# A change to a kernel

A Trainium2 kernel in Tile. Each change is traced through the code before it is run; then its result is given, and at the end why.

## The inputs

From the reference program:

~~~python
D_MODEL = 1024
BATCH = 1
SEQ = 1024
DEPTH = 2
CTX_LEN = 256
GRID_W = 64
N_MIXERS = 3
ROPE_BASE = 10000.0
EPS = 1e-6
BLOCK = 128
A_HEADS = 16
A_KV_HEADS = 4
A_GROUP = A_HEADS // A_KV_HEADS
A_HEAD_DIM = D_MODEL // A_HEADS
A_WIDTH = A_HEADS * A_HEAD_DIM
A_KV_WIDTH = A_KV_HEADS * A_HEAD_DIM
A_IN = 2 * A_WIDTH + 2 * A_KV_WIDTH
WINDOW = 128
B_HEADS = 16
B_NOPE = 64
B_ROPE = 32
B_V = 64
B_Q_LORA = D_MODEL // 2
B_KV_LORA = D_MODEL // 4
B_WIDTH = B_HEADS * B_V
B_IN = B_Q_LORA + B_KV_LORA + B_ROPE + B_WIDTH
C_INNER = 2 * D_MODEL
C_HEAD_DIM = 64
C_HEADS = C_INNER // C_HEAD_DIM
C_GROUPS = 4
C_HPG = C_HEADS // C_GROUPS
C_STATE = 128
C_CONV_K = 3
C_CHUNK = 128
C_CONV_DIM = C_INNER + 2 * C_GROUPS * C_STATE
C_IN = C_INNER + C_CONV_DIM + 2 * C_HEADS
DT_MIN = 1e-3
DT_MAX = 1e-1
kernel_name = "hybrid_interleaved_swa_mla_ssd_prefix_ctx"
F32 = jnp.float32
_drawn_inputs = setup_inputs
def setup_inputs(seed: int = 0) -> dict:
    key = jax.random.key(seed)
    ks = iter(jax.random.split(key, 40))
    def nrm(shape, scale):
        return jax.random.normal(next(ks), shape, jnp.float32) * scale
    def gain(shape):
        return 1.0 + nrm(shape, 0.05)
    D = D_MODEL
    n_a, n_b, n_c = (len(range(k, DEPTH, N_MIXERS)) for k in range(N_MIXERS))
    dt_cols = jnp.where(jnp.arange(C_IN) >= C_INNER + C_CONV_DIM, 0.1, 1.0).astype(jnp.float32)
    dt0 = jnp.exp(jax.random.uniform(next(ks), (n_c, 2, C_HEADS), jnp.float32, math.log(DT_MIN), math.log(DT_MAX)))
    a_init = jax.random.uniform(next(ks), (n_c, 2, C_HEADS), jnp.float32, 1.0, 16.0)
    return {
        "x": nrm((BATCH, SEQ, D), 1.0),
        "c": nrm((BATCH, D), 1.0),
        "ctx": nrm((BATCH, CTX_LEN, D), 1.0),
        "c_ctx": nrm((D,), 1.0),
        "ada_w": nrm((DEPTH, D, 3 * D), 0.5 * D ** -0.5),
        "ada_b": nrm((DEPTH, 3 * D), 0.02),
        "norm_g": gain((DEPTH, D)),
        "final_g": gain((D,)),
        "a_w_in": nrm((n_a, D, A_IN), D ** -0.5),
        "a_sink": nrm((n_a, A_HEADS), 1.0),
        "a_w_out": nrm((n_a, A_WIDTH, D), A_WIDTH ** -0.5),
        "b_w_in": nrm((n_b, D, B_IN), D ** -0.5),
        "b_q_norm": gain((n_b, B_Q_LORA)),
        "b_w_uq": nrm((n_b, B_Q_LORA, B_HEADS * (B_NOPE + B_ROPE)), B_Q_LORA ** -0.5),
        "b_kv_norm": gain((n_b, B_KV_LORA)),
        "b_w_ukv": nrm((n_b, B_KV_LORA, B_HEADS * (B_NOPE + B_V)), B_KV_LORA ** -0.5),
        "b_w_out": nrm((n_b, B_WIDTH, D), B_WIDTH ** -0.5),
        "c_w_in": nrm((n_c, D, C_IN), D ** -0.5) * dt_cols,
        "c_conv_w": nrm((n_c, C_CONV_K, C_CONV_DIM), C_CONV_K ** -0.5),
        "c_conv_b": nrm((n_c, C_CONV_DIM), 0.02),
        "c_dt_bias": dt0 + jnp.log(-jnp.expm1(-dt0)),
        "c_a_log": jnp.log(a_init),
        "c_d": 1.0 + nrm((n_c, C_HEADS), 0.1),
        "c_norm": gain((n_c, C_INNER)),
        "c_w_out": nrm((n_c, C_INNER, D), C_INNER ** -0.5),
    }
def setup_inputs(seed=0):
    import zlib
    import numpy as np
    out = dict(_drawn_inputs(seed))
    spreads = {}
    factors = {'ctx': 4.702,
     'ada_b': 8.0,
     'norm_g': 8.0,
     'a_sink': 8.0,
     'b_q_norm': 8.0,
     'b_w_uq': 4.357,
     'b_kv_norm': 8.0}
    for name, (base, spread) in spreads.items():
        noise = np.random.default_rng([zlib.crc32(name.encode()), seed]).standard_normal(out[name].shape)
        drawn = base * np.exp(spread * noise) if base else spread * noise
        out[name] = __import__('jax').numpy.asarray(drawn.astype(out[name].dtype))
    for name, factor in factors.items():
        out[name] = (out[name] * factor).astype(out[name].dtype)
    return out
~~~

## The kernel

This version passes the check below. Parts that the changes do not touch are left out, as marked.

~~~python
from contextlib import ExitStack
import numpy as np
import concourse.bass as bass
import concourse.tile as tile
from concourse import mybir
from concourse._compat import with_exitstack
F32 = mybir.dt.float32
F32R = mybir.dt.float32r
BF16 = mybir.dt.bfloat16
AF = mybir.ActivationFunctionType
ALU = mybir.AluOpType
AX = mybir.AxisListType
PSUM = bass.MemoryType.PSUM
DRAM = bass.MemoryType.DRAM
D = 1024
SEQ = 1024
CTX = 256
TOK = SEQ + CTX
NT = TOK // 128
NP = TOK // 256
EPS = 1e-6
KB = 256
R_KB = 152
F_KB = 52
NEG = -1e30
A_SCALE = 64 ** -0.5
B_SCALE = 96 ** -0.5
class Ring:
    def __init__(self, arena, offs_kb, words):
        self.bufs = [arena[:, int(o * KB) : int(o * KB) + words] for o in offs_kb]
        self.i = 0
    def next(self):
        b = self.bufs[self.i % len(self.bufs)]
        self.i += 1
        return b
def shp(ap, *dims):
    n = 1
    for d in dims:
        n *= d
    ap = ap[:, 0:n]
    if len(dims) == 1:
        return ap
    names = "abcdefg"[: len(dims)]
    kw = {c: d for c, d in zip(names[1:], dims[1:])}
    return ap.rearrange("p (" + " ".join(names) + ") -> p " + " ".join(names), **kw)
@with_exitstack
def kernel_body(ctx: ExitStack, tc: tile.TileContext, t, out, dbg=None):
    nc = tc.nc
    dbg = dbg or {}
    cpool = ctx.enter_context(tc.tile_pool(name="cpool", bufs=1))
    dpool = ctx.enter_context(tc.tile_pool(name="dpool", bufs=1, space=DRAM))
    ppool = ctx.enter_context(tc.tile_pool(name="ppool", bufs=1, space=PSUM))
    PB = ppool.tile([128, 8, 512], F32, name="PB")
    R = cpool.tile([128, R_KB * KB], F32R, name="arena_r")
    F = cpool.tile([128, F_KB * KB], F32, name="arena_f")
    ident = cpool.tile([128, 128], F32, name="ident")
    small = cpool.tile([128, 512], F32, name="small")
    krF = cpool.tile([128, NT, 32], F32, name="krF")
    q0_d = dpool.tile([TOK, D], F32, name="q0_d")
    g0_d = dpool.tile([8, 128, TOK], F32, name="g0_d")
    x1_d = dpool.tile([TOK, D], F32, name="x1_d")
    q1_d = dpool.tile([SEQ, 16 * 96], F32, name="q1_d")
    g1_d = dpool.tile([8, 128, SEQ], F32, name="g1_d")
    og_d = dpool.tile([8, 128, SEQ], F32, name="og_d")
    gate_d = dpool.tile([2, 2, D], F32, name="gate_d")
    load = nc.sync.dma_start
    load2 = nc.scalar.dma_start
    def r_at(kb, *dims):
        n = int(np.prod(dims))
        return shp(R[:, int(kb * KB) : int(kb * KB) + n], *dims)
    def f_at(kb, *dims):
        n = int(np.prod(dims))
        return shp(F[:, int(kb * KB) : int(kb * KB) + n], *dims)
    _so = [0]
    def sm(n):
        o = _so[0]
        _so[0] += n
        assert _so[0] <= 512
        return small[:, o : o + n]
    class Banks:
        def __init__(self, *banks):
            self.banks = banks
            self.i = 0
        def __call__(self):
            b = self.banks[self.i % len(self.banks)]
            self.i += 1
            if isinstance(b, int):
                return PB[:, b, :]
            return PB[:, b[0] : b[0] + 2, :].rearrange("p a b -> p (a b)")
    pss = Banks(0, 1, 2, 3, 4, 5)
    pst = Banks(6, 7)
    def split(hi, lo, src, lo_eng=None):
        nc.scalar.copy(hi, src)
        (lo_eng or nc.vector).tensor_sub(lo, src, hi.bitcast(F32))
    def mm3(o, a, b, first, last):
        (ah, al), (bh, bl) = a, b
        nc.tensor.matmul(o, ah, bh, start=first, stop=False)
        nc.tensor.matmul(o, al, bh, start=False, stop=False)
        nc.tensor.matmul(o, ah, bl, start=False, stop=last)
    cc = sm(16)
    load(out=cc, in_=t["cc"])
    sc = sm(16)
    nc.vector.memset(sc, 0.0)
    nc.scalar.activation(sc, sc, AF.Silu)
    nc.scalar.activation(sc, cc, AF.Silu)
    sc = shp(sc, 8, 2)
    sel = shp(sm(4), 2, 2)
    nc.vector.memset(sel, 0.0)
    for i in range(2):
        nc.vector.memset(sel[:, i, i : i + 1], 1.0)
    mhalf = sm(1)
    nc.vector.memset(mhalf, -0.5)
    adab = shp(sm(48), 2, 24)
    ng = shp(sm(16), 2, 8)
    sink8 = sm(16)
    def load_small():
        load2(out=ident, in_=t["ident"])
        load2(out=adab, in_=t["adab_col"].rearrange("p (l j) -> p l j", l=2))
        load2(out=ng, in_=t["norm_g_col"].rearrange("p (l j) -> p l j", l=2))
        load2(out=sink8, in_=t["a_sink"].partition_broadcast(128))
        nc.vector.tensor_scalar_mul(sink8, sink8, 1.0 / A_SCALE)
    class AdaLN:
        def __init__(self, layer):
            self.layer = layer
            self.A = shp(sm(16), 8, 2)
            self.B = shp(sm(16), 8, 2)
        def product(self, cb, stage, res):
            ps = pss()
            for k in range(0, 8, 2):
                w = shp(stage.next(), 2, 512)
                src = t["ada_w"][self.layer, k * 128 : k * 128 + 256, cb * 512 : cb * 512 + 512]
                src = src.rearrange("(k p) n -> p k n", p=128)
                if k == 0 and cb == 2:
                    for i in range(2):
                        load(out=w[:, i, :], in_=src[:, i, :])
                else:
                    load(out=w, in_=src)
# ... lines 138 to 140 left out
            yield
        def product_vec(self, cb, stage, acc, res):
            nw = 1 if self.layer == 1 and cb >= 4 else 2
            accs = [acc.next() for _ in range(nw)]
# ... lines 145 to 156 left out
            res.append(ps)
        def half(self, what, prod, tmp):
            l = self.layer
            rows = []
# ... lines 161 to 178 left out
        def gate(self, cb, prod, tmp):
            l = self.layer
            res = []
            yield from prod(cb, res)
            ps = res[0]
            m = tmp.next()
            load2(out=m[0:2], in_=t["ada_b"][l, cb * 512 : cb * 512 + 512].partition_broadcast(2))
            nc.vector.tensor_add(m[0:2], ps[0:2], m[0:2])
            load2(out=gate_d[l, :, (cb - 4) * 512 : (cb - 4) * 512 + 512], in_=m[0:2])
    def build_x(p, src, xr, xtr, junk):
        xt = shp(xtr.next(), 8, 256)
        for j in range(2):
# ... lines 191 to 197 left out
            for q in range(2):
                ps = shp(pst(), 4, 128)
                for c in range(4):
                    nc.tensor.transpose(ps[:, c, :], x[:, (4 * q + c) * 128 : (4 * q + c + 1) * 128], ident)
                nc.scalar.copy(xt[:, 4 * q : 4 * q + 4, j * 128 : j * 128 + 128], ps)
        return xt
    def build_h(p, xt, hT, A, B, fast=False):
        w = 1 if p == 0 else 0
        for k in range(8):
            nc.vector.tensor_scalar(xt[:, k, :], xt[:, k, :], A[:, k, w : w + 1], B[:, k, w : w + 1], ALU.mult, ALU.add)
            if k % 2:
                hi = hT[:, 0, k - 1 : k + 1, :]
                nc.scalar.copy(hi, xt[:, k - 1 : k + 1, :])
                eng = nc.vector if fast or k % 4 == 1 else nc.gpsimd
                eng.tensor_sub(hT[:, 1, k - 1 : k + 1, :], xt[:, k - 1 : k + 1, :], hi.bitcast(F32))
    class SmallRing:
        def __init__(self, n, w):
            self.t = shp(sm(n * w), n, w)
            self.n = n
            self.i = 0
        def __call__(self):
            b = self.t[:, self.i % self.n, :]
            self.i += 1
            return b
    sm_ring = SmallRing(24, 4)
    sm_ring8 = SmallRing(6, 8)
    sm_ring12 = SmallRing(6, 12)
    def load_w(dst, src, stage, nk, n, lo_eng=None, col0=0):
        per = max(1, 512 // n)
        for k in range(0, nk, per):
            st = shp(stage.next(), per, n)
            load(out=st, in_=src[k * 128 : (k + per) * 128, col0 : col0 + n].rearrange("(k p) n -> p k n", p=128))
            split(dst[:, 0, k : k + per, :], dst[:, 1, k : k + per, :], st, lo_eng or nc.gpsimd)
    def rope(o, u, cos, sin, nh, dim, tmp):
        hf = dim // 4
        nc.vector.tensor_mul(o, u, cos.unsqueeze(1).to_broadcast([128, nh, dim]))
        uv = u.rearrange("p h (a b c) -> p h a b c", a=2, b=2)
        sv = sin.rearrange("p (a b c) -> p a b c", a=2, b=2)
        tv = tmp.rearrange("p h (a b c) -> p h a b c", a=2, b=2)
        for b in range(2):
            nc.vector.tensor_mul(
                tv[:, :, :, b, :],
                uv[:, :, :, 1 - b, :],
                sv[:, :, b, :].unsqueeze(1).to_broadcast([128, nh, 2, hf]),
            )
        nc.gpsimd.tensor_add(o, o, tmp)
    hT = [r_at(16 * p, 2, 8, 256) for p in range(NP)]
    wst = [80, 96]
    kT = r_at(112, 4, TOK)
    V = r_at(132, NT, 4, 128)
    cosa = f_at(0, 8, 64)
# ... lines 249 to 257 left out
    def src0(i):
        if i < 2:
            return t["ctx"][i * 128 : i * 128 + 128, :]
        return t["x"][(i - 2) * 128 : (i - 1) * 128, :]
    w_in = t["a_w_in"]
    blocks = [1280, 1024, 0, 256, 512, 768, 1536, 1792, 2048, 2304]
    wt = {}
    def fetch(bi, eng=None):
        wt[bi] = r_at(wst[bi % 2], 2, 8, 256)
        load_w(wt[bi], w_in, stg, 8, 256, lo_eng=eng, col0=blocks[bi])
# ... lines 268 to 273 left out
    for _ in s1:
        pass
    fetch(0, nc.vector)
    for _ in ada0.half(0, prod0, mtmp):
# ... lines 278 to 281 left out
    def ada_vec():
        stage = Ring(F, [14, 16, 18, 20], 512)
        acc = Ring(F, [22, 24, 26, 28], 512)
        tmp = Ring(F, [30, 32], 512)
        for cb in (4, 5):
            yield from ada0.gate(cb, lambda c, res: ada0.product_vec(c, stage, acc, res), tmp)
        vec = lambda c, res: ada1.product_vec(c, stage, acc, res)
        for what in (1, 0):
            yield from ada1.half(what, vec, tmp)
        for cb in (4, 5):
            yield from ada1.gate(cb, vec, tmp)
    ada_steps = ada_vec()
    def proj_a(bi, p):
        c0 = blocks[bi]
        W = wt[bi]
# ... lines 297 to 337 left out
        def rest():
            for ti, kk in kks:
                pt = shp(pst(), 4, 128)
                for hh in range(4):
                    nc.tensor.transpose(pt[:, hh, :], kk[:, hh].rearrange("p b c -> p (b c)"), ident)
                nc.scalar.copy(kT[:, :, ti * 128 : ti * 128 + 128], pt)
# ... lines 344 to 350 left out
    rbr = Ring(F, [42, 47], 256)
    or1, or2, rtr = (Ring(F, [o], 256) for o in (43, 44, 45))
    Pr = Ring(F, [14 + 2.5 * i for i in range(8)], 640)
# ... lines 354 to 358 left out
    qtr = Ring(R, [80, 84], 1024)
# ... lines 360 to 363 left out
    psv = Banks(5)
    def load_wo(Wo, src, ring, engs):
        i = 0
        for k in range(8):
            for c in range(2):
                st = ring.next()
                load(out=st, in_=src[k * 128 : k * 128 + 128, c * 512 : c * 512 + 512])
                cs = slice(c * 512, c * 512 + 512)
                split(Wo[k][:, 0, cs], Wo[k][:, 1, cs], st, engs[i % len(engs)])
                i += 1
    class UnitA:
        def __init__(self, ti, g):
            self.ti, self.g = ti, g
            self.isx = ti >= 2
            self.k0, self.k1 = max(2, ti - 1), min(NT - 1, ti + 1)
            self.nloc = (self.k1 - self.k0 + 1) if self.isx else 0
            self.chunks = (list(range(self.k0, self.k1 + 1)) if self.isx else []) + [0, 1]
            self.m = len(self.chunks)
            self.nk = self.m * 128
            self.Ps = []
            self.PT = {}
        def prep(self):
            ti, g = self.ti, self.g
            qd = shp(qr.next(), 4, 2, 64)
            for b in range(2):
                load(
                    out=qd[:, :, b, :],
                    in_=q0_d[ti * 128 : ti * 128 + 128, g * 256 : g * 256 + 256].rearrange("p (h d) -> p h d", h=4),
                )
            self.gt = shp(gr.next(), 2, 128)
            load(out=self.gt, in_=g0_d[2 * g : 2 * g + 2, :, ti * 128 : ti * 128 + 128].rearrange("c p n -> p c n"))
            pq = shp(pst3(), 4, 128)
            for h in range(4):
                nc.tensor.transpose(pq[:, h, :], qd[:, h].rearrange("p b c -> p (b c)"), ident)
            self.qT = shp(qtr.next(), 2, 4, 128)
            split(self.qT[:, 0], self.qT[:, 1], pq)
            self.mx, self.nm, self.den, self.esk = sm_ring(), sm_ring(), sm_ring(), sm_ring()
        def score(self, h):
            g, qT = self.g, self.qT
            P = Pr.next()
            self.Ps.append(P)
            sk = sink8[:, 4 * g + h : 4 * g + h + 1]
            nl = self.nloc * 128
            parts = [(nl, 256, 0, 0)]
            if nl:
                parts.append((0, nl, self.k0 * 128, (self.k0 - (self.ti - 1)) * 128))
            mx = None
            for i, (po, n, ko, mo) in enumerate(parts):
                S = pss3()[:, 0:n]
                nc.tensor.matmul(S, qT[:, 0, h, :], kT[:, g, ko : ko + n], start=True, stop=False)
                nc.tensor.matmul(S, qT[:, 1, h, :], kT[:, g, ko : ko + n], start=False, stop=True)
                prev = sk if mx is None else mx
                mx = (self.mx if i == 0 else self.esk)[:, h : h + 1]
                o, mk = P[:, po : po + n], mask[:, mo : mo + n]
                if i == 0:
                    mk = zeros
                nc.vector.tensor_tensor_reduce(o, S, mk, 1.0, prev, ALU.add, ALU.max, mx)
            nm = self.nm[:, h : h + 1]
            nc.vector.tensor_scalar_mul(nm, mx, -A_SCALE)
            nc.scalar.activation(
                P[:, 0 : self.nk], P[:, 0 : self.nk], AF.Exp, bias=nm, scale=A_SCALE, accum_out=self.den[:, h : h + 1]
            )
        def post(self):
            g, esk = self.g, self.esk
            nc.vector.scalar_tensor_tensor(esk, sink8[:, 4 * g : 4 * g + 4], A_SCALE, self.nm, ALU.mult, ALU.add)
            nc.scalar.activation(esk, esk, AF.Exp)
        def post2(self):
            den = self.den
            nc.vector.tensor_add(den, den, self.esk)
            nc.vector.reciprocal(den, den)
            self.rb = rbr.next()
            nc.vector.tensor_copy(shp(self.rb, 4, 64), den.unsqueeze(2).to_broadcast([128, 4, 64]))
        def T(self, ci):
            pt = shp(pst3(), 4, 128)
            for h in range(4):
                nc.tensor.transpose(pt[:, h, :], self.Ps[h][:, ci * 128 : ci * 128 + 128], ident)
            PT = shp(ptr.next(), 2, 512)
            split(shp(PT[:, 0], 4, 128), shp(PT[:, 1], 4, 128), pt)
            self.PT[ci] = PT
        def PV(self, ci):
            if ci == 0:
                self.pv = psv()
            PT = self.PT.pop(ci)
            for s in range(2):
                nc.tensor.matmul(
                    self.pv, V[:, self.chunks[ci], self.g, :], PT[:, s],
                    start=ci == 0 and s == 0, stop=ci == self.m - 1 and s == 1,
                )
        def fin(self, og):
            self.og = og
            pvv = self.pv.rearrange("p (j e q) -> p j e q", j=2, e=2)
            o, o2 = shp(or1.next(), 2, 128), shp(or2.next(), 2, 128)
            for e, a, b in ((0, 0, 64), (1, 64, 0)):
                nc.scalar.copy(o[a : a + 64], pvv[b : b + 64, :, e, :])
                nc.scalar.copy(o2[a : a + 64], pvv[a : a + 64, :, e, :])
            self.o, self.o2 = o, o2
        def fin2(self, fast=False):
            g, og = self.g, self.og
            o, o2 = self.o, self.o2
            rt = shp(pst3(), 4, 128)
            for j in range(2):
                nc.tensor.transpose(rt[:, j, :], self.rb[:, j * 128 : j * 128 + 128], ident)
            rs = shp(rtr.next(), 2, 128)
            nc.scalar.copy(rs, rt[:, 0:2, :])
            eng = nc.vector if fast else nc.gpsimd
            eng.tensor_add(o, o, o2)
            eng.tensor_mul(rs, rs, self.gt)
            eng.tensor_mul(o, o, rs)
            hi = og[:, 0, 2 * g : 2 * g + 2, :]
            eng.tensor_copy(hi, o)
            eng.tensor_sub(og[:, 1, 2 * g : 2 * g + 2, :], o, hi.bitcast(F32))
    def outproj(ti, og, last=False):
        x = xr0.next()
        load(out=x, in_=src0(ti))
        gate = gx if ti >= 2 else gc
        cs = [slice(c * 512, c * 512 + 512) for c in range(2)]
# ... lines 480 to 494 left out
        load(out=x1_d[ti * 128 : ti * 128 + 128, :], in_=x)
    units = [UnitA(ti, g) for ti in (2, 0, 3, 1, 4, 5, 6, 7, 8, 9) for g in range(4)]
# ... lines 497 to 525 left out
    tq = iter([(u, c) for u in units for c in range(u.m)])
    def next_T():
        n = next(tq, None)
        if n:
            n[0].T(n[1])
    for _ in range(2):
# ... lines 532 to 535 left out
    for ui, u in enumerate(units):
# ... lines 537 to 540 left out
        nu = units[ui + 1] if ui + 1 < len(units) else None
        nnu = units[ui + 2] if ui + 2 < len(units) else None
# ... lines 543 to 590 left out
    def src1(i):
        return x1_d[i * 128 : i * 128 + 128, :]
# ... lines 593 to 596 left out
    wt1 = {}
    def fetch1(bi, eng=None):
        kind, c0, n = blocks1[bi]
        nk = 4 if kind == "uq" else 8
        wt1[bi] = r_at(wst1[bi % 2], 2, nk, n)
        load_w(wt1[bi], t["b_w_uq"] if kind == "uq" else w_in1, stg, nk, n, lo_eng=eng, col0=c0)
    def rstd(ps, n, st):
        nc.scalar.activation(junk[:, 0:n], ps, AF.Square, accum_out=st[:, 0:1])
        nc.gpsimd.tensor_scalar(st[:, 1:2], st[:, 0:1], 1.0 / n, EPS, ALU.mult, ALU.add)
        nc.gpsimd.tensor_tensor(st[:, 2:3], st[:, 1:2], mhalf, ALU.pow)
        return st[:, 2:3]
    fetch1(0, nc.vector)
    xts = {0: build_x(0, src1, xr, xtr, junk)}
    build_h(0, xts.pop(0), hT1[0], ada1.A, ada1.B, fast=True)
    xts[1] = build_x(1, src1, xr, xtr, junk)
    build_h(1, xts.pop(1), hT1[1], ada1.A, ada1.B, fast=True)
    load2(out=cosb, in_=t["cos_b"].rearrange("p (t d) -> p t d", t=8))
    load2(out=sinb, in_=t["sin_b"].rearrange("p (t d) -> p t d", t=8))
    for _ in last_outproj:
# ... lines 616 to 621 left out
    def flush(n=0):
        while len(pend) > n:
            pend.pop(0)()
    def kv_tile(ti):
        p, j = ti // 2, ti % 2
        W = wt1[0]
# ... lines 628 to 646 left out
        def rest():
            pt = pst()
            for c in range(2):
                nc.tensor.transpose(pt[:, c * 128 : c * 128 + 128], e[:, c * 128 : c * 128 + 128], ident)
            ts = slice(ti * 128, ti * 128 + 128)
            split(ckvT[:, 0, :, ts], ckvT[:, 1, :, ts], shp(pt[:, 0:256], 2, 128))
# ... lines 653 to 667 left out
        def rest():
            pt = shp(pst(), 4, 128)
            for c in range(4):
                nc.tensor.transpose(pt[:, c, :], e[:, c * 128 : c * 128 + 128], ident)
            ts = slice(ti * 128, ti * 128 + 128)
            split(cqT[0][:, :, ts], cqT[1][:, :, ts], pt)
        pend.append(rest)
    def uq_tile(bi, ti):
        c0 = blocks1[bi][1]
        W = wt1[bi]
        ts = slice(ti * 128, ti * 128 + 128)
# ... lines 679 to 686 left out
        load(out=q1_d[ts, c0 : c0 + 384].rearrange("p (h d) -> p h d", h=4), in_=e)
    def g_tile(bi, p):
        c0 = blocks1[bi][1]
        W = wt1[bi]
        ps = PB[:, 5, :] if bi >= 9 and p == 4 else pss()
        for j in range(2):
            for k in range(8):
                mm3(
                    ps[:, j * 256 : j * 256 + 256],
                    [W[:, s, k, j * 128 : j * 128 + 128] for s in range(2)],
                    [hT1[p][:, s, k, :] for s in range(2)],
                    k == 0, k == 7,
                )
        gg = ev.next()
        nc.scalar.activation(gg, ps, AF.Silu)
        ch = (c0 - 800) // 128
        load(out=g1_d[ch : ch + 2, :, (p - 1) * 256 : p * 256].rearrange("c p n -> p c n"), in_=shp(gg, 2, 256))
    for ti in range(NT):
# ... lines 705 to 711 left out
    for ti in range(8):
# ... lines 713 to 719 left out
        for ti in range(8):
            uq_tile(bi, ti)
        fetch1(bi + 2)
    for k in range(2):
        for c in range(4):
            st = stg.next()[:, 0:512]
            load(out=st, in_=t["b_w_ukv"][k * 128 : k * 128 + 128, c * 512 : c * 512 + 512])
            dst = ukK if c < 2 else ukV
            cs = slice((c % 2) * 512, (c % 2) * 512 + 512)
            split(dst[:, 0, k, cs], dst[:, 1, k, cs], st, nc.gpsimd)
    for bi in (7, 8):
        for p in range(1, NP):
# ... lines 732 to 736 left out
    ]
    kTb = [r_at(o, 2, TOK) for o in (0, 16, 26)]
    qtr = Ring(R, [10, 36, 40], 1024)
    ptr = Ring(R, [44, 48, 52, 56], 1024)
    Pr = Ring(F, [14, 19, 24, 36, 0, 5, 29, 47], 1280)
    qlr = Ring(F, [41], 1536)
    glr = Ring(F, [10], 512)
    otr = Ring(F, [12], 512)
    rbr = Ring(F, [34, 35], 256)
    KEYB = ((0, 512), (512, 512), (1024, 256))
    pss4 = Banks(0, 1, 2, 3)
    pst4 = Banks(4, 6, 7)
    psv = Banks(5)
    def make_kr(bufs):
        for c0, cn in ((0, 4), (4, 4), (8, 2)):
            pt = pst4()
            for c in range(cn):
                nc.tensor.transpose(pt[0:32, c * 128 : c * 128 + 128], krF[:, c0 + c, :], ident)
            for i in bufs:
                kt = kTb[i]
                ts = slice(c0 * 128, (c0 + cn) * 128)
                split(kt[64:96, 0, ts], kt[64:96, 1, ts], pt[0:32, 0 : cn * 128])
    def make_V(quad):
        Vq = Vb[quad % 2]
        for tp in range(NP):
            ps = pst4()
            for j in range(2):
                ti = 2 * tp + j
                for k in range(2):
                    mm3(
                        ps[:, j * 256 : j * 256 + 256],
                        [ckvT[:, s, k, ti * 128 : ti * 128 + 128] for s in range(2)],
                        [ukV[:, s, k, quad * 256 : quad * 256 + 256] for s in range(2)],
                        k == 0, k == 1,
                    )
            for j in range(2):
                u = shp(ps[:, j * 256 : j * 256 + 256], 4, 64)
                split(Vq[2 * tp + j][:, :, 0:64], Vq[2 * tp + j][:, :, 64:128], u)
            yield
    def make_K(pair):
        for n0, n in ((0, 512), (512, 512), (1024, 256)):
            ps = pst4()
            for k in range(2):
                mm3(
                    ps[:, 0:n],
                    [ukK[:, s, k, pair * 128 : pair * 128 + 128] for s in range(2)],
                    [ckvT[:, s, k, n0 : n0 + n] for s in range(2)],
                    k == 0, k == 1,
                )
            for e in range(2):
                kt = kTb[(2 * pair + e) % 3]
                split(kt[0:64, 0, n0 : n0 + n], kt[0:64, 1, n0 : n0 + n], ps[64 * e : 64 * e + 64, 0:n])
            yield
    WoB = [r_at(o, 2, 1024) for o in (134, 142, 114, 122, 64, 72, 80, 88)]
    class UnitB:
        def __init__(self, i):
            self.i = i
            self.pair, self.half, self.e = i // 4, i // 2 % 2, i % 2
            self.h = 2 * self.pair + self.e
            self.Ps = []
            self.PT = {}
        def prep(self):
            pair, half, e = self.pair, self.half, self.e
            if half == 0 and e == 0:
                UnitB.ql = shp(qlr.next(), 8, 192)
                load(out=UnitB.ql, in_=q1_d[:, pair * 192 : pair * 192 + 192].rearrange("(t p) d -> p t d", p=128))
            pq = pst4()
            for b in range(4):
                nc.tensor.transpose(
                    pq[0:96, b * 128 : b * 128 + 128], UnitB.ql[:, half * 4 + b, e * 96 : e * 96 + 96], ident
                )
            self.qT = shp(qtr.next(), 2, 512)
            split(self.qT[0:96, 0], self.qT[0:96, 1], pq[0:96])
            self.den = shp(sm_ring12(), 4, 3)
        def score(self, b):
            kt = kTb[self.h % 3]
            q = [self.qT[0:96, s, b * 128 : b * 128 + 128] for s in range(2)]
            P = Pr.next()
            self.Ps.append(P)
            mx = sm_ring()
            Ss = []
            for i, (n0, n) in enumerate(KEYB):
                S = pss4()[:, 0:n]
                Ss.append(S)
                mm3(S, q, [kt[0:96, s, n0 : n0 + n] for s in range(2)], True, True)
                nc.vector.reduce_max(mx[:, i : i + 1], S, AX.X)
            nc.vector.reduce_max(mx[:, 3:4], mx[:, 0:3], AX.X, negate=True)
            for i, (n0, n) in enumerate(KEYB):
                nc.scalar.activation(
                    P[:, n0 : n0 + n], Ss[i], AF.Exp, bias=mx[:, 3:4], accum_out=self.den[:, b, i : i + 1]
                )
            if b == 3:
                if self.e == 0:
                    UnitB.rec = sm_ring8()
                self.rec = UnitB.rec
                r = self.rec[:, self.e * 4 : self.e * 4 + 4]
                nc.vector.reduce_sum(r, self.den, AX.X)
                nc.vector.reciprocal(r, r)
        def T(self, c):
            pt = pst4()
            for b in range(4):
                nc.tensor.transpose(pt[:, b * 128 : b * 128 + 128], self.Ps[b][:, c * 128 : c * 128 + 128], ident)
            PT = shp(ptr.next(), 2, 512)
            split(PT[:, 0], PT[:, 1], pt)
            self.PT[c] = PT
        def PV(self, c):
            if c == 0:
                self.pv = psv()
            PT = self.PT.pop(c)
            Vq = Vb[(self.pair // 2) % 2]
            for s in range(2):
                nc.tensor.matmul(
                    self.pv, Vq[c][:, 2 * (self.pair % 2) + self.e, :], PT[:, s],
                    start=c == 0 and s == 0, stop=c == NT - 1 and s == 1,
                )
        def fin(self):
            if self.e == 0:
                UnitB.o = otr.next()
                UnitB.gt = glr.next()
                load(out=UnitB.gt, in_=g1_d[self.pair, :, self.half * 512 : self.half * 512 + 512])
            o, gt, pv = UnitB.o, UnitB.gt, self.pv
            a, b2 = (slice(0, 64), slice(64, 128)) if self.e == 0 else (slice(64, 128), slice(0, 64))
            nc.scalar.copy(o[a], pv[b2])
            nc.vector.tensor_add(o[a], pv[a], o[a])
            if self.e == 0:
                return
            rec = self.rec.rearrange("p (e b) -> p b e", e=2).unsqueeze(3)
            rt = pst4()
            for b in range(0, 4, 2):
                rb = shp(rbr.next(), 2, 2, 64)
                nc.gpsimd.tensor_copy(rb, rec[:, b : b + 2].to_broadcast([128, 2, 2, 64]))
                for i in range(2):
                    o1 = (b + i) * 128
                    nc.tensor.transpose(rt[:, o1 : o1 + 128], rb[:, i].rearrange("p e d -> p (e d)"), ident)
            nc.vector.tensor_mul(gt, gt, rt)
            nc.gpsimd.tensor_mul(gt, o, gt)
            load(out=og_d[self.pair, :, self.half * 512 : self.half * 512 + 512], in_=gt)
    gx1 = f_at(14, 1024)
    fg = f_at(18, 1024)
    ogl = Ring(F, [22], 1024)
    yr = Ring(F, [26, 36], 512)
    xr1 = Ring(F, [38, 42, 47], 1024)
    junk1 = f_at(28, 256).bitcast(BF16)
    ogr1 = Ring(R, [0, 26], 2048)
    pso1 = Banks(0, 1, 2, 3)
    def out_tiles():
        load2(out=gx1, in_=gate_d[1, 0, :].partition_broadcast(128))
        load2(out=fg, in_=t["final_g"].partition_broadcast(128))
        for ti in range(8):
            ts = slice(ti * 128, ti * 128 + 128)
            o = shp(ogl.next(), 8, 128)
            load(out=o, in_=og_d[:, :, ts].rearrange("c p n -> p c n"))
            og = shp(ogr1.next(), 2, 8, 128)
            split(og[:, 0], og[:, 1], o)
            x = xr1.next()
            load(out=x, in_=x1_d[256 + ti * 128 : 384 + ti * 128, :])
            st = sm_ring()
            for c in range(2):
                cs = slice(c * 512, c * 512 + 512)
                ps = pso1()
                for k in range(8):
                    mm3(ps, [og[:, s, k, :] for s in range(2)], [WoB[k][:, s, cs] for s in range(2)], k == 0, k == 7)
                    if k % 4 == 3:
                        yield
                y = yr.next()
                nc.vector.tensor_mul(y, ps, gx1[:, cs])
                nc.vector.tensor_add(x[:, cs], x[:, cs], y)
                nc.scalar.activation(junk1, x[:, cs], AF.Square, accum_out=st[:, c : c + 1])
            nc.gpsimd.tensor_add(st[:, 2:3], st[:, 0:1], st[:, 1:2])
            nc.gpsimd.tensor_scalar(st[:, 2:3], st[:, 2:3], 1.0 / D, EPS, ALU.mult, ALU.add)
            nc.gpsimd.tensor_tensor(st[:, 3:4], st[:, 2:3], mhalf, ALU.pow)
            for c in range(2):
                cs = slice(c * 512, c * 512 + 512)
                nc.vector.scalar_tensor_tensor(x[:, cs], x[:, cs], st[:, 3:4], fg[:, cs], ALU.mult, ALU.mult)
                load(out=out[ts, cs], in_=x[:, cs])
    NU = 32
    units = [UnitB(i) for i in range(NU)]
    vk = make_V(0)
    for p in range(1, NP):
        if p == 4:
            next(vk, None)
            make_kr((0, 1))
            for _ in make_K(0):
                pass
            units[0].prep()
        g_tile(9, p)
        if p == 3:
            next(vk)
            next(vk)
        if p == 4:
            next(vk)
            next(vk)
            next(vk, None)
            for b in range(4):
                units[0].score(b)
        g_tile(10, p)
    make_kr((2,))
    units[1].prep()
    units[1].score(0)
    LAG = 2
    SCORE_AT = (0, 3, 5)
    ts = [(u, c) for u in units for c in range(NT)]
    tq = iter(ts)
    def next_T():
        n = next(tq, None)
        if n:
            n[0].T(n[1])
    for _ in range(LAG):
        next_T()
    out_fill = out_tiles()
    for ui, u in enumerate(units):
        nu = units[ui + 1] if ui + 1 < NU else None
        nnu = units[ui + 2] if ui + 2 < NU else None
        fill = iter(())
        if ui % 4 == 2 and u.pair < 7:
            fill = make_K(u.pair + 1)
        if ui % 8 in (4, 5) and u.pair < 7:
            if ui % 8 == 4:
                vfill = make_V(u.pair // 2 + 1)
            fill = vfill
        for c in range(NT):
            if nu and c in SCORE_AT:
                nu.score(SCORE_AT.index(c) + 1)
            if c == 4 and nnu:
                nnu.prep()
            next_T()
            u.PV(c)
            if c == NT - LAG and nnu:
                nnu.score(0)
            if c % 3 == 1:
                next(fill, None)
            if ui == NU - 3 and c == 5:
                load_wo(WoB, t["b_w_out"], Ring(F, [41, 43, 45], 512), [nc.gpsimd])
            if ui == NU - 1:
                next(out_fill, None)
        u.fin()
    for _ in out_fill:
        pass
_OUT = (1, SEQ, D)
def _rope_tables(dim):
    f = np.float32
    nf = dim // 4
    inv = (f(10000.0) ** (-np.arange(nf, dtype=f) / f(nf))).astype(f)
    row = np.repeat(np.arange(SEQ // 64), 64).astype(f)
    col = (np.arange(SEQ) % 64).astype(f)
    ar = row[:, None] * inv
    ac = col[:, None] * inv
    ang = np.concatenate([ar, ar, ac, ac], axis=-1)
    sign = np.concatenate([-np.ones(nf, f), np.ones(nf, f)] * 2)
    return np.cos(ang).astype(f), (np.sin(ang) * sign).astype(f)
def _arrays(a):
    g = lambda n: np.ascontiguousarray(np.asarray(a[n]))
    cos_a, sin_a = _rope_tables(64)
    cos_b, sin_b = _rope_tables(32)
    qi = np.arange(128)[:, None]
    kj = np.arange(384)[None, :]
    mask = np.where(np.abs(kj - 128 - qi) <= 128, 0.0, NEG).astype(np.float32)
    tab = lambda v: v.reshape(8, 128, -1).transpose(1, 0, 2).reshape(128, -1)
# ... lines 995 to 1022 left out
def kernel(**inputs):
# ... lines 1024 to 1027 left out
    t = {
        k: nc.dram_tensor(k, v.shape, mybir.dt.from_np(v.dtype), kind="ExternalInput").ap() for k, v in arrays.items()
    }
    out = nc.dram_tensor("out", (SEQ, D), F32, kind="ExternalOutput").ap()
# ... lines 1032 to 1036 left out
~~~

## The check

Each version is built for the chip and then run in the instruction-level simulator with its race detector on. The run must end, and the outputs must be finite and agree with the reference within bounds. A version can fail by a data race, a semaphore race, a deadlock, NaN or inf, wrong values, a read of memory that it has not written, or a refusal by the build. The simulator fills memory that was never written with NaN and refuses most reads of bytes that still belong to an earlier tile. Tile gives a tile its slot at its first write; tiles of one tag take their slots in the order in which the code first writes them, while other ready work may be reordered; a deadlock over slots is found when the kernel is built.

## Change 1, to the kernel above

~~~diff
--- before.py
+++ after.py
@@ -110,6 +110,9 @@
         nc.vector.memset(sel[:, i, i : i + 1], 1.0)
     mhalf = sm(1)
     nc.vector.memset(mhalf, -0.5)
+    const = sm(2)
+    nc.vector.memset(const[:, 0:1], 1.0)
+    nc.vector.memset(const[:, 1:2], 0.0)
     adab = shp(sm(48), 2, 24)
     ng = shp(sm(16), 2, 8)
     sink8 = sm(16)
@@ -220,8 +223,6 @@
             self.i += 1
             return b
     sm_ring = SmallRing(24, 4)
-    sm_ring8 = SmallRing(6, 8)
-    sm_ring12 = SmallRing(6, 12)
     def load_w(dst, src, stage, nk, n, lo_eng=None, col0=0):
         per = max(1, 512 // n)
         for k in range(0, nk, per):
@@ -738,24 +739,32 @@
     kTb = [r_at(o, 2, TOK) for o in (0, 16, 26)]
     qtr = Ring(R, [10, 36, 40], 1024)
     ptr = Ring(R, [44, 48, 52, 56], 1024)
-    Pr = Ring(F, [14, 19, 24, 36, 0, 5, 29, 47], 1280)
-    qlr = Ring(F, [41], 1536)
-    glr = Ring(F, [10], 512)
-    otr = Ring(F, [12], 512)
-    rbr = Ring(F, [34, 35], 256)
+    Er = Ring(F, [14, 16, 18, 20, 22, 24], 512)
+    accr = Ring(F, [26, 28, 36, 38, 40], 512)
+    qlr = Ring(F, [45, 30], 1536)
+    glr = Ring(F, [0, 2], 512)
+    otr = Ring(F, [4, 8], 1024)
+    recr = Ring(F, [12], 512)
+    half1 = f_at(44, 2, 128)
     KEYB = ((0, 512), (512, 512), (1024, 256))
-    pss4 = Banks(0, 1, 2, 3)
-    pst4 = Banks(4, 6, 7)
-    psv = Banks(5)
+    psm = PB[:, 0:3, :].rearrange("p a b -> p (a b)")
+    pst4 = Banks(3, 4, 5)
+    psv = Banks(6)
+    psx = Banks(7)
     def make_kr(bufs):
         for c0, cn in ((0, 4), (4, 4), (8, 2)):
-            pt = pst4()
+            pt = psx()
             for c in range(cn):
                 nc.tensor.transpose(pt[0:32, c * 128 : c * 128 + 128], krF[:, c0 + c, :], ident)
             for i in bufs:
                 kt = kTb[i]
                 ts = slice(c0 * 128, (c0 + cn) * 128)
                 split(kt[64:96, 0, ts], kt[64:96, 1, ts], pt[0:32, 0 : cn * 128])
+        for i in bufs:
+            for s in range(2):
+                nc.vector.tensor_copy(kTb[i][96:97, s, :], const[96:97, s : s + 1].to_broadcast([1, TOK]))
+    def zero_q(i):
+        nc.vector.tensor_copy(shp(qtr.bufs[i], 2, 512)[96:97, 1, :], const[96:97, 1:2].to_broadcast([1, 512]))
     def make_V(quad):
         Vq = Vb[quad % 2]
         for tp in range(NP):
@@ -774,7 +783,7 @@
                 split(Vq[2 * tp + j][:, :, 0:64], Vq[2 * tp + j][:, :, 64:128], u)
             yield
     def make_K(pair):
-        for n0, n in ((0, 512), (512, 512), (1024, 256)):
+        for n0, n in KEYB:
             ps = pst4()
             for k in range(2):
                 mm3(
@@ -791,54 +800,52 @@
     class UnitB:
         def __init__(self, i):
             self.i = i
-            self.pair, self.half, self.e = i // 4, i // 2 % 2, i % 2
+            self.pair, self.e, self.half = i // 4, i // 2 % 2, i % 2
             self.h = 2 * self.pair + self.e
-            self.Ps = []
             self.PT = {}
         def prep(self):
             pair, half, e = self.pair, self.half, self.e
             if half == 0 and e == 0:
                 UnitB.ql = shp(qlr.next(), 8, 192)
                 load(out=UnitB.ql, in_=q1_d[:, pair * 192 : pair * 192 + 192].rearrange("(t p) d -> p t d", p=128))
-            pq = pst4()
+            pq = psx()
             for b in range(4):
                 nc.tensor.transpose(
                     pq[0:96, b * 128 : b * 128 + 128], UnitB.ql[:, half * 4 + b, e * 96 : e * 96 + 96], ident
                 )
             self.qT = shp(qtr.next(), 2, 512)
             split(self.qT[0:96, 0], self.qT[0:96, 1], pq[0:96])
-            self.den = shp(sm_ring12(), 4, 3)
-        def score(self, b):
+            self.mx = sm_ring()
+        def top(self, b):
             kt = kTb[self.h % 3]
-            q = [self.qT[0:96, s, b * 128 : b * 128 + 128] for s in range(2)]
-            P = Pr.next()
-            self.Ps.append(P)
-            mx = sm_ring()
-            Ss = []
-            for i, (n0, n) in enumerate(KEYB):
-                S = pss4()[:, 0:n]
-                Ss.append(S)
-                mm3(S, q, [kt[0:96, s, n0 : n0 + n] for s in range(2)], True, True)
-                nc.vector.reduce_max(mx[:, i : i + 1], S, AX.X)
-            nc.vector.reduce_max(mx[:, 3:4], mx[:, 0:3], AX.X, negate=True)
-            for i, (n0, n) in enumerate(KEYB):
-                nc.scalar.activation(
-                    P[:, n0 : n0 + n], Ss[i], AF.Exp, bias=mx[:, 3:4], accum_out=self.den[:, b, i : i + 1]
+            for n0, n in KEYB:
+                nc.tensor.matmul(
+                    psm[:, n0 : n0 + n], self.qT[0:96, 0, b * 128 : b * 128 + 128], kt[0:96, 0, n0 : n0 + n],
+                    start=True, stop=True,
                 )
-            if b == 3:
-                if self.e == 0:
-                    UnitB.rec = sm_ring8()
-                self.rec = UnitB.rec
-                r = self.rec[:, self.e * 4 : self.e * 4 + 4]
-                nc.vector.reduce_sum(r, self.den, AX.X)
-                nc.vector.reciprocal(r, r)
-        def T(self, c):
-            pt = pst4()
+            nc.vector.reduce_max(self.mx[:, b : b + 1], psm[:, 0:TOK], AX.X, negate=True)
+        def shift(self):
+            pm = psx()
             for b in range(4):
-                nc.tensor.transpose(pt[:, b * 128 : b * 128 + 128], self.Ps[b][:, c * 128 : c * 128 + 128], ident)
+                nc.tensor.transpose(pm[0:1, b * 128 : b * 128 + 128], self.mx[:, b : b + 1], ident)
+            nc.scalar.copy(self.qT[96:97, 0], pm[0:1])
+        def score(self, c):
+            kt = kTb[self.h % 3]
+            S = pst4()
+            cs = slice(c * 128, c * 128 + 128)
+            mm3(S, [kt[0:97, s, cs] for s in range(2)], [self.qT[0:97, s] for s in range(2)], True, True)
+            E = Er.next()
+            nc.scalar.activation(E, S, AF.Exp)
             PT = shp(ptr.next(), 2, 512)
-            split(PT[:, 0], PT[:, 1], pt)
+            split(PT[:, 0], PT[:, 1], E)
             self.PT[c] = PT
+            if c == 0:
+                self.E0 = E
+            elif c == 1:
+                self.acc = accr.next()
+                nc.gpsimd.tensor_add(self.acc, self.E0, E)
+            else:
+                nc.gpsimd.tensor_add(self.acc, self.acc, E)
         def PV(self, c):
             if c == 0:
                 self.pv = psv()
@@ -850,46 +857,68 @@
                     start=c == 0 and s == 0, stop=c == NT - 1 and s == 1,
                 )
         def fin(self):
-            if self.e == 0:
-                UnitB.o = otr.next()
-                UnitB.gt = glr.next()
-                load(out=UnitB.gt, in_=g1_d[self.pair, :, self.half * 512 : self.half * 512 + 512])
-            o, gt, pv = UnitB.o, UnitB.gt, self.pv
+            if self.e == 0 and self.half == 0:
+                UnitB.o = shp(otr.next(), 2, 512)
+                UnitB.accs = {}
+            UnitB.accs[self.e, self.half] = self.acc
+            self.o = UnitB.o[:, self.half, :]
+            pv, o = self.pv, self.o
             a, b2 = (slice(0, 64), slice(64, 128)) if self.e == 0 else (slice(64, 128), slice(0, 64))
             nc.scalar.copy(o[a], pv[b2])
             nc.vector.tensor_add(o[a], pv[a], o[a])
+            if self.e == 1:
+                self.gt = glr.next()
+                load(out=self.gt, in_=g1_d[self.pair, :, self.half * 512 : self.half * 512 + 512])
+                self.ac2 = [UnitB.accs[e, self.half] for e in range(2)]
+        def fin2(self):
             if self.e == 0:
                 return
-            rec = self.rec.rearrange("p (e b) -> p b e", e=2).unsqueeze(3)
-            rt = pst4()
-            for b in range(0, 4, 2):
-                rb = shp(rbr.next(), 2, 2, 64)
-                nc.gpsimd.tensor_copy(rb, rec[:, b : b + 2].to_broadcast([128, 2, 2, 64]))
-                for i in range(2):
-                    o1 = (b + i) * 128
-                    nc.tensor.transpose(rt[:, o1 : o1 + 128], rb[:, i].rearrange("p e d -> p (e d)"), ident)
-            nc.vector.tensor_mul(gt, gt, rt)
-            nc.gpsimd.tensor_mul(gt, o, gt)
+            pd = psx()
+            for e in range(2):
+                nc.tensor.matmul(pd, half1[:, e, :], self.ac2[e], start=e == 0, stop=e == 1)
+            rec, gt = recr.next(), self.gt
+            nc.vector.reciprocal(rec, pd)
+            nc.vector.tensor_mul(gt, gt, rec)
+            nc.gpsimd.tensor_mul(gt, self.o, gt)
             load(out=og_d[self.pair, :, self.half * 512 : self.half * 512 + 512], in_=gt)
-    gx1 = f_at(14, 1024)
-    fg = f_at(18, 1024)
-    ogl = Ring(F, [22], 1024)
-    yr = Ring(F, [26, 36], 512)
-    xr1 = Ring(F, [38, 42, 47], 1024)
-    junk1 = f_at(28, 256).bitcast(BF16)
-    ogr1 = Ring(R, [0, 26], 2048)
-    pso1 = Banks(0, 1, 2, 3)
+    gx1 = f_at(4, 1024)
+    fg = f_at(30, 1024)
+    ogl = Ring(F, [34, 14], 1024)
+    yr = Ring(F, [42, 49], 512)
+    xr1 = Ring(F, [45, 18, 22], 1024)
+    junk1 = f_at(51, 256).bitcast(BF16)
+    ogr1 = Ring(R, [16, 26], 2048)
+    pso1 = Banks(0, 1, 2)
+    def wo_pieces():
+        ring = Ring(F, [45, 47, 49], 512)
+        pieces = [(k, slice(c * 512, c * 512 + 512)) for k in range(8) for c in range(2)]
+        staged = []
+        for i in range(len(pieces) + 2):
+            if i < len(pieces):
+                k, cs = pieces[i]
+                st = ring.next()
+                load(out=st, in_=t["b_w_out"][k * 128 : k * 128 + 128, cs])
+                staged.append((k, cs, st))
+            if i >= 2:
+                k, cs, st = staged.pop(0)
+                split(WoB[k][:, 0, cs], WoB[k][:, 1, cs], st, nc.gpsimd if i % 2 else nc.vector)
+                yield
     def out_tiles():
         load2(out=gx1, in_=gate_d[1, 0, :].partition_broadcast(128))
         load2(out=fg, in_=t["final_g"].partition_broadcast(128))
+        def fetch(ti):
+            o = shp(ogl.next(), 8, 128)
+            load(out=o, in_=og_d[:, :, ti * 128 : ti * 128 + 128].rearrange("c p n -> p c n"))
+            x = xr1.next()
+            load(out=x, in_=x1_d[256 + ti * 128 : 384 + ti * 128, :])
+            return o, x
+        nxt = fetch(0)
+        yield
         for ti in range(8):
             ts = slice(ti * 128, ti * 128 + 128)
-            o = shp(ogl.next(), 8, 128)
-            load(out=o, in_=og_d[:, :, ts].rearrange("c p n -> p c n"))
+            o, x = nxt
             og = shp(ogr1.next(), 2, 8, 128)
             split(og[:, 0], og[:, 1], o)
-            x = xr1.next()
-            load(out=x, in_=x1_d[256 + ti * 128 : 384 + ti * 128, :])
             st = sm_ring()
             for c in range(2):
                 cs = slice(c * 512, c * 512 + 512)
@@ -898,6 +927,8 @@
                     mm3(ps, [og[:, s, k, :] for s in range(2)], [WoB[k][:, s, cs] for s in range(2)], k == 0, k == 7)
                     if k % 4 == 3:
                         yield
+                if c == 0 and ti + 1 < 8:
+                    nxt = fetch(ti + 1)
                 y = yr.next()
                 nc.vector.tensor_mul(y, ps, gx1[:, cs])
                 nc.vector.tensor_add(x[:, cs], x[:, cs], y)
@@ -910,6 +941,7 @@
                 nc.vector.scalar_tensor_tensor(x[:, cs], x[:, cs], st[:, 3:4], fg[:, cs], ALU.mult, ALU.mult)
                 load(out=out[ts, cs], in_=x[:, cs])
     NU = 32
+    LAG = 3
     units = [UnitB(i) for i in range(NU)]
     vk = make_V(0)
     for p in range(1, NP):
@@ -918,58 +950,69 @@
             make_kr((0, 1))
             for _ in make_K(0):
                 pass
+            zero_q(0)
             units[0].prep()
         g_tile(9, p)
         if p == 3:
             next(vk)
             next(vk)
         if p == 4:
+            for b in range(4):
+                units[0].top(b)
             next(vk)
             next(vk)
             next(vk, None)
-            for b in range(4):
-                units[0].score(b)
+            units[0].shift()
         g_tile(10, p)
+    zero_q(1)
+    zero_q(2)
+    for e in range(2):
+        for b in range(2):
+            nc.vector.memset(half1[:, e, b * 64 : b * 64 + 64], 1.0 if e == b else 0.0)
     make_kr((2,))
     units[1].prep()
-    units[1].score(0)
-    LAG = 2
-    SCORE_AT = (0, 3, 5)
-    ts = [(u, c) for u in units for c in range(NT)]
-    tq = iter(ts)
-    def next_T():
-        n = next(tq, None)
+    sq = iter([(u, c) for u in units for c in range(NT)])
+    def next_score():
+        n = next(sq, None)
         if n:
-            n[0].T(n[1])
-    for _ in range(LAG):
-        next_T()
+            n[0].score(n[1])
+    for i in range(LAG):
+        next_score()
+        if i < 2:
+            units[1].top(i)
     out_fill = out_tiles()
+    wo_fill = wo_pieces()
+    kfill = vfill = iter(())
     for ui, u in enumerate(units):
         nu = units[ui + 1] if ui + 1 < NU else None
         nnu = units[ui + 2] if ui + 2 < NU else None
-        fill = iter(())
-        if ui % 4 == 2 and u.pair < 7:
-            fill = make_K(u.pair + 1)
-        if ui % 8 in (4, 5) and u.pair < 7:
-            if ui % 8 == 4:
-                vfill = make_V(u.pair // 2 + 1)
-            fill = vfill
+        if ui % 4 == 1 and u.pair < 7:
+            kfill = make_K(u.pair + 1)
+        if ui % 8 == 4 and u.pair < 7:
+            vfill = make_V(u.pair // 2 + 1)
         for c in range(NT):
-            if nu and c in SCORE_AT:
-                nu.score(SCORE_AT.index(c) + 1)
-            if c == 4 and nnu:
+            if nu and c in (1, 3):
+                nu.top(2 + c // 2)
+            if nu and c == 5:
+                nu.shift()
+            if nnu and c == 3:
                 nnu.prep()
-            next_T()
+            if nnu and c in (6, 8):
+                nnu.top((c - 6) // 2)
+            next_score()
             u.PV(c)
-            if c == NT - LAG and nnu:
-                nnu.score(0)
-            if c % 3 == 1:
-                next(fill, None)
-            if ui == NU - 3 and c == 5:
-                load_wo(WoB, t["b_w_out"], Ring(F, [41, 43, 45], 512), [nc.gpsimd])
-            if ui == NU - 1:
+            if c == 2 and ui:
+                units[ui - 1].fin2()
+            if (ui % 4 == 1 and c == 8) or (ui % 4 == 2 and c in (0, 2)):
+                next(kfill, None)
+            if ui % 8 in (4, 5) and c in (1, 4, 7):
+                next(vfill, None)
+            if 28 <= ui and c % 2 == 0:
+                next(wo_fill, None)
+            if ui == NU - 1 and (c == 3 or c > 6):
                 next(out_fill, None)
         u.fin()
+    units[-1].fin2()
     for _ in out_fill:
         pass
 _OUT = (1, SEQ, D)
~~~

### Trace

1. Hunks in order.
- `const = sm(2)`: two new columns of `small`, 1.0 and 0.0.
- `sm_ring8` and `sm_ring12` removed.
- F rings re-laid in KiB: `Er` 14 to 26, `accr` 26, 28, 36, 38, 40, `qlr` 45 and 30 (6 each), `glr` 0, 2, `otr` 4, 8, `recr` 12, `half1` 44. PSUM: `psm` banks 0 to 2, `pst4` 3 to 5, `psv` 6, `psx` 7.
- `make_kr` uses `psx` and writes row 96 of `kTb`. `zero_q` writes row 96 of the lo half of `qtr`.
- `make_K` loops over `KEYB`, same values.
- `UnitB`: `e` and `half` swapped; new `top`, `shift`, transposed `score`; denominators in `acc`, then `fin2` through `half1`.
- Output buffers moved; `wo_pieces`; prefetching `fetch`.
- Schedule: `LAG = 3`, new points for `kfill`, `wo_fill`, `out_fill`, `fin2`.

2. Space. `small` gains 2 and loses 48 + 72 columns. The highest F offset is `junk1`, 51 to 52 KiB, and `qlr` ends at 51; both fit `F_KB = 52`. All buffers are slices of the single tiles `F`, `R`, `PB`, so Tile orders accesses by traced order, and the live question is which value each read sees in that order.

3. Are the new operands legal? Row 96 starts a quadrant, and `const[96:97]` starts on the same partition as its destination. `nc.scalar.copy(self.qT[96:97, 0], pm[0:1])` shifts partitions as `split(kt[64:96, ...], pt[0:32, ...])` does, with one input from PSUM. Each `top` matmul writes 512, 512 or 256 columns, one bank each, within the limit in the Trainium skill, "PSUM — Partial Sum Buffer". The GpSimd adds touch only F. The `fin2` matmul has two fp32 SBUF operands, `half1` [128,128] and `acc` [128,512]. On a 97-row contraction, or one reduce over three banks, the Trainium skill does not say enough to settle the build; this stays a small open risk.

4. Shift arithmetic. `mm3` forms kh·qh + kl·qh + kh·ql. Row 96 has kh = 1, kl = 0, ql = 0, qh = −max, so each score gets −max of its query column. `mx` column b transposes to columns b·128 of `pm[0:1]`, matching `qT`. Rounding of the max is common to numerator and denominator. `zero_q(0)` precedes `units[0].prep()`, and `zero_q(1)`, `zero_q(2)` precede the first scores on those slots. `split` writes rows 0:96 only, so the zeros survive.

5. Order within a unit. For unit n, `prep` comes at (n−2, c=3), `top` 0 and 1 at c=6 and 8, `top(2 + c // 2)` gives 2 and 3 at (n−1, c=1 and 3), `shift` at c=5. `next_score` at (ui, c) issues global score 10·ui + c + 3, so unit n starts at (n−1, c=7), after `shift`. `qtr` slot n%3 was last read by unit n−3, whose scores end at (n−3, c=6). `ptr` has 4 slots: at (0,0) score 3 takes slot 3 before `PV(0)` reads slot 0; at (0,1) score 4 reuses slot 0 after that read. `E0` is read one score later, inside 6 slots.

6. `accr`, 5 slots. Unit n+5 first writes the slot of unit n at (n+4, c=8). Unit n with e = 0 is read by `fin2` of unit n+2 at (n+3, c=2), which is earlier. `half1[:, e, :]` routes the sum of head e to partitions 64e to 64e+64, the same rows as `o[a]`.

7. K buffers. `make_K(1)` writes heads 2 and 3 into slots 2 and 0, at (1,8), (2,0), (2,2). Slot 0 holds head 0, used by units 0 and 1; scores end at (1,6), so the overwrite is safe. Head 2 is first read by `units[4].top(0)` at (2,6), after all three chunks. Pair 6 to 7 repeats this at ui = 25, 26. V: `vfill` gets 6 calls for 5 yields at ui = 4, 5, into the other `Vb`; the last is at 20, 21, since pair 7 starts at 28 and `u.pair < 7` fails there.

8. `wo_fill`. Calls at ui = 28 to 31, five each: 16 pieces done by (31,0). The first call loads i = 0, 1, 2 then splits piece 0; i = 3 reuses slot 0 after that split. The ring covers 45 to 51, `qlr` slot 0. Pair 7 uses slot 1 (30 to 36); pair 6 was last read by `units[27].prep()` at (25,3). `WoB` overlays lie on left-out layouts (`ckvT`, `ukK`, `ukV`, `Vb`), as the old call at ui = 29 did; the last `make_K` ends at (26,2).

9. Is `og_d` written before `fetch(0)` reads it? Units 28 to 31 are (e, half) = (0,0), (0,1), (1,0), (1,1). `units[30].fin2()` stores pair 7, columns 0:512, at (31,2); `fetch(0)` runs at (31,3). Calls at c = 7, 8, 9 advance three yields of tile 0 and run `fetch(1)`, columns 128:256. Columns 512 onward are fetched after `units[-1].fin2()`. That suspicion closes.

10. What do the loads at (31,3) overwrite? `gx1 = f_at(4, 1024)` covers 4 to 8, `otr` slot 0. Pair 7 takes slot 7%2 = 1, 8 to 12; pair 6's slot was last read at (28,2). `fg` covers 30 to 34, `qlr` slot 1, last read by `units[31].prep()` at (29,3). `x` at 45 to 49 follows the last `wo` split at (31,0). `ogl` slot 0 is `Ring(F, [34, 14], 1024)`: 1024 words are 4 KiB, so 34 to 38, which covers `accr` slot 2 at 36 to 38. Slots: unit 28 has 3 (38), 29 has 4 (40), 30 has 0 (26), 31 has 1 (28), 27 has 2 (36). Unit 27 was read at (28,2), so slot 2 is dead and the overlap harms nothing.

11. Later writes at (31,7) to (31,9). Unit 31's scores end at (31,6). `ogr1` slot 0, R 16 to 24, overlays `kTb[1]`; head 15 uses slot 0, head 13 left slot 1 earlier. Banks 0 to 2 were last used by `top` at (30,3). `fetch(1)` at c=9 writes F 14 to 18 and 18 to 22, `Er` slots whose final add was traced at (31,6). `yr` 42 to 44 and 49 to 51 avoid `half1` at 44 to 45 and `acc` at 40 to 42 and 28 to 30, which the final `fin2` reads. `xr1` slot 2 (22 to 26) and `junk1` touch nothing live. `ogr1` slot 1 (R 26 to 34) is `kTb[2]`, dead.

12. PSUM groups. The `pv` group in bank 6 has no other writer; `fin` reads it before the next `PV(0)`. Each `psx()` and `pst4()` group is consumed in the call that writes it. `half1` and the new rings overlay left-out F buffers, written only after the last `g_tile` is traced, except `qlr` at 45; those lines are not printed.

13. Weighing. No printed read precedes its writer and no live slot is overwritten. The riskiest new access is `fetch(0)` at (31,3), writing over `accr` slot 2 and reading `og_d`; `if c == 2 and ui: units[ui - 1].fin2()` closes both. Remaining doubt lies in the build's treatment of the 97-row float32r matmul and the left-out layout under `qlr`. The version is expected to pass.

Verdict before the run: it passes the check (chance of passing: 66 in 100).

### Result

The version passed the check.

## Why change 1 passed

A near version produced NaN or inf:

~~~text
NonfiniteError: dt.float32@PB_63_set+2048:[[4096, 128], [1, 512]]_acted has 32315 nonfinite elements, 49.30877685546875%
~~~

From that version to this one (the hunks that bear on the fault; 2 others are left out):

~~~diff
--- before.py
+++ after.py
@@ -882,23 +882,42 @@
             nc.gpsimd.tensor_mul(gt, self.o, gt)
             load(out=og_d[self.pair, :, self.half * 512 : self.half * 512 + 512], in_=gt)
-    gx1 = f_at(14, 1024)
-    fg = f_at(18, 1024)
-    ogl = Ring(F, [22], 1024)
-    yr = Ring(F, [26, 36], 512)
-    xr1 = Ring(F, [38, 42, 47], 1024)
-    junk1 = f_at(28, 256).bitcast(BF16)
-    ogr1 = Ring(R, [0, 26], 2048)
-    pso1 = Banks(0, 1, 2, 3)
+    gx1 = f_at(4, 1024)
+    fg = f_at(30, 1024)
+    ogl = Ring(F, [34, 14], 1024)
+    yr = Ring(F, [42, 49], 512)
+    xr1 = Ring(F, [45, 18, 22], 1024)
+    junk1 = f_at(51, 256).bitcast(BF16)
+    ogr1 = Ring(R, [16, 26], 2048)
+    pso1 = Banks(0, 1, 2)
+    def wo_pieces():
+        ring = Ring(F, [45, 47, 49], 512)
+        pieces = [(k, slice(c * 512, c * 512 + 512)) for k in range(8) for c in range(2)]
+        staged = []
+        for i in range(len(pieces) + 2):
+            if i < len(pieces):
+                k, cs = pieces[i]
+                st = ring.next()
+                load(out=st, in_=t["b_w_out"][k * 128 : k * 128 + 128, cs])
+                staged.append((k, cs, st))
+            if i >= 2:
+                k, cs, st = staged.pop(0)
+                split(WoB[k][:, 0, cs], WoB[k][:, 1, cs], st, nc.gpsimd if i % 2 else nc.vector)
+                yield
     def out_tiles():
         load2(out=gx1, in_=gate_d[1, 0, :].partition_broadcast(128))
         load2(out=fg, in_=t["final_g"].partition_broadcast(128))
+        def fetch(ti):
+            o = shp(ogl.next(), 8, 128)
+            load(out=o, in_=og_d[:, :, ti * 128 : ti * 128 + 128].rearrange("c p n -> p c n"))
+            x = xr1.next()
+            load(out=x, in_=x1_d[256 + ti * 128 : 384 + ti * 128, :])
+            return o, x
+        nxt = fetch(0)
+        yield
         for ti in range(8):
             ts = slice(ti * 128, ti * 128 + 128)
-            o = shp(ogl.next(), 8, 128)
-            load(out=o, in_=og_d[:, :, ts].rearrange("c p n -> p c n"))
+            o, x = nxt
             og = shp(ogr1.next(), 2, 8, 128)
             split(og[:, 0], og[:, 1], o)
-            x = xr1.next()
-            load(out=x, in_=x1_d[256 + ti * 128 : 384 + ti * 128, :])
             st = sm_ring()
             for c in range(2):
@@ -986,7 +1008,7 @@
             if ui % 8 in (4, 5) and c in (1, 4, 7):
                 next(vfill, None)
-            if ui == NU - 3 and c == 5:
-                load_wo(WoB, t["b_w_out"], Ring(F, [45, 47, 49], 512), [nc.gpsimd])
-            if ui == NU - 1 and c > 2:
+            if 28 <= ui and c % 2 == 0:
+                next(wo_fill, None)
+            if ui == NU - 1 and (c == 3 or c > 6):
                 next(out_fill, None)
         u.fin()
~~~

The weakest place is the output stage, which starts inside the last unit and shares F and R with buffers that unit 31 still uses. Both arenas are single tiles, so the traced order in the code decides what each read sees.

The near version kept `ogr1 = Ring(R, [0, 26], 2048)` and called `out_fill` under `ui == NU - 1 and c > 2`. At (31,3) `split(og[:, 0], og[:, 1], o)` wrote R 0 to 8 KiB, inside `kTb[0]` (0 to 10), which holds head 15. Scores 7, 8 and 9 of unit 31 follow at c = 4, 5, 6 and read overwritten K rows, the ones row 96 included, so the shift by the maximum is lost. `gx1`, `fg` and `ogl` (14 to 26) also lay over all of `Er`. The message names a [128,512] region of `PB` at offset 2048, bank 4, one of the `pst4` score banks, with the suffix `_acted`. It does not name the writer, but the bank fits: 20 `make_V`, 24 `make_K` and 317 score calls of `pst4` precede score 7 of unit 31, and 361 mod 3 = 1 gives bank 4.

The passing version moves the slot to `[16, 26]`, the dead `kTb[1]`, and the `yield` after `nxt = fetch(0)` with `(c == 3 or c > 6)` allows only loads until c = 7, issued at c = 3 into F 4 to 8, 30 to 38 and 45 to 49, none live. Which of these edits alone suffices is not run.

The trace in hindsight. Steps 10 and 11 decided it: they placed each output-stage write against unit 31's live buffers. Step 7 says of slot 0 "scores end at (1,6), so the overwrite is safe" and is right, as is "the last is at 20, 21": `ui % 8 == 4` gives 4, 12, 20, 28, and `u.pair < 7` drops 28. The result settles the doubts of step 3: the 97-row contraction and the three-bank `reduce_max` build and pass in the simulator; on a chip they are not run. Steps 8 and 12 rested on left-out layouts under `WoB`, `qlr` and `half1`; the pass shows no harmful overlap there.

To carry over. When a later stage is interleaved into the last loop trips and its buffers are hand-placed offsets in one arena tile, compare each offset range and the trip of its first write with the last read of the buffer beneath it.
